# A change to a kernel

A Trainium2 kernel in raw Bass. Each change is traced through the code before it is run; then its result is given, and at the end why.

## The inputs

From the reference program:

~~~python
D_MODEL = 2048
BATCH = 1
SEQ = 256
DEPTH = 1
DEC_BATCH = 8
DEC_SEQ = 4
PAST_LEN = 256
PAGE_SIZE = 128
N_HEADS = 16
HEAD_DIM = 128
N_KV_HEADS = 4
GROUP = N_HEADS // N_KV_HEADS
IDX_HEADS = 16
IDX_DIM = 128
TOPK_MAX = 256
ROPE_THETA = 10000.0
Q_BLOCK = 128
POOL_WINDOWS = (2, 4, 8, 16)
N_POOL_GROUPS = 4
POOL_GROUP_DIM = 256
D_POOL = N_POOL_GROUPS * POOL_GROUP_DIM
POOL_OUT_DIM = D_MODEL // N_POOL_GROUPS
POOL_STATE = max(POOL_WINDOWS) - 1
PEER_HEADS = 8
PEER_N_KEYS = 128
PEER_N_EXPERTS = PEER_N_KEYS * PEER_N_KEYS
PEER_D_KEY = 256
PEER_HALF = PEER_D_KEY // 2
PEER_TOPK = 16
TOK_BLOCK = 128
EPS = 1e-6
Q_COLS = N_HEADS * HEAD_DIM
KV_COLS = N_KV_HEADS * HEAD_DIM
IDXQ_COLS = IDX_HEADS * IDX_DIM
W_IN_COLS = Q_COLS + 2 * KV_COLS + IDXQ_COLS + IDX_DIM + IDX_HEADS + D_POOL + 2 * D_MODEL
kernel_name = 'dsa_pool_peer_adaln_hybrid_step'
_drawn_inputs = setup_inputs
def setup_inputs(seed: int = 0) -> dict:
    key = jax.random.key(seed)
    ks = jax.random.split(key, 24)
    f32 = jnp.float32
    n_pages = PAST_LEN // PAGE_SIZE
    n_used = DEC_BATCH * n_pages
    n_pool = n_used + (n_used + 3) // 4
    def nrm(k, shape, s=1.0):
        return jax.random.normal(k, shape, f32) * s
    page_table = jax.random.permutation(ks[0], n_pool)[:n_used].reshape(DEC_BATCH, n_pages).astype(jnp.int32)
    return {
        'x_prompt': nrm(ks[1], (BATCH, SEQ, D_MODEL)),
        'x_sample': nrm(ks[2], (DEC_BATCH, DEC_SEQ, D_MODEL)),
        'cache_k': nrm(ks[3], (n_pool, PAGE_SIZE, N_KV_HEADS, HEAD_DIM)),
        'cache_v': nrm(ks[4], (n_pool, PAGE_SIZE, N_KV_HEADS, HEAD_DIM)),
        'cache_idx_k': nrm(ks[5], (n_pool, PAGE_SIZE, IDX_DIM)),
        'state_pool': nrm(ks[6], (DEC_BATCH, POOL_STATE, D_POOL)),
        'page_table': page_table,
        'c_prompt': nrm(ks[7], (BATCH, D_MODEL)),
        'c_sample': nrm(ks[8], (DEC_BATCH, D_MODEL)),
        'norm1_g': 1.0 + nrm(ks[9], (D_MODEL,), 0.02),
        'norm2_g': 1.0 + nrm(ks[10], (D_MODEL,), 0.02),
        'w_mod': nrm(ks[11], (D_MODEL, 6 * D_MODEL), D_MODEL ** -0.5),
        'b_mod': nrm(ks[12], (6 * D_MODEL,), 0.02),
        'w_in': nrm(ks[13], (D_MODEL, W_IN_COLS), D_MODEL ** -0.5),
        'q_norm_g': 1.0 + nrm(ks[14], (HEAD_DIM,), 0.02),
        'k_norm_g': 1.0 + nrm(ks[15], (HEAD_DIM,), 0.02),
        'w_attn_proj': nrm(ks[16], (Q_COLS, D_MODEL), Q_COLS ** -0.5),
        'w_pool': nrm(ks[17], (N_POOL_GROUPS, POOL_GROUP_DIM, POOL_OUT_DIM), POOL_GROUP_DIM ** -0.5),
        'pool_scale': 1.0 + nrm(ks[18], (D_MODEL,), 0.02),
        'w_out': nrm(ks[19], (D_MODEL, D_MODEL), D_MODEL ** -0.5),
        'w_peer_q': nrm(ks[20], (D_MODEL, PEER_HEADS * PEER_D_KEY), D_MODEL ** -0.5),
        'peer_keys': nrm(ks[21], (PEER_HEADS, 2, PEER_N_KEYS, PEER_HALF), PEER_HALF ** -0.5),
        'peer_u': nrm(ks[22], (PEER_N_EXPERTS, D_MODEL), D_MODEL ** -0.5),
        'peer_v': nrm(ks[23], (PEER_N_EXPERTS, D_MODEL), PEER_HEADS ** -0.5),
    }
def setup_inputs(seed=0):
    import zlib
    import numpy as np
    out = dict(_drawn_inputs(seed))
    spreads = {}
    factors = {'norm1_g': 3.067,
     'norm2_g': 20.24,
     'q_norm_g': 23.706,
     'k_norm_g': 7.846,
     'pool_scale': 4.703}
    for name, (base, spread) in spreads.items():
        noise = np.random.default_rng([zlib.crc32(name.encode()), seed]).standard_normal(out[name].shape)
        drawn = base * np.exp(spread * noise) if base else spread * noise
        out[name] = __import__('jax').numpy.asarray(drawn.astype(out[name].dtype))
    for name, factor in factors.items():
        out[name] = (out[name] * factor).astype(out[name].dtype)
    return out
~~~

## The kernel

This version passes the check below. Parts that the changes do not touch are left out, as marked.

~~~python
import math
from contextlib import ExitStack, contextmanager
import numpy as np
import concourse.bass as bass
from concourse import mybir
F32 = mybir.dt.float32
BF16 = mybir.dt.bfloat16
F32R = mybir.dt.float32r
I32 = mybir.dt.int32
U32 = mybir.dt.uint32
ALU = mybir.AluOpType
ACT = mybir.ActivationFunctionType
AX = mybir.AxisListType
P = 128
D = 2048
KT = D // P
TP = 256
NB, NT = 8, 4
TS = NB * NT
T = TP + TS
TILES = [(0, 128), (128, 128), (256, 32)]
HQ, HK, GR = 16, 4, 4
PAST = 256
LS = PAST + NT
# ... lines 25 to 36 left out
EARLY = 8
# ... lines 38 to 69 left out
def constants():
# ... lines 71 to 80 left out
    mix = np.zeros((P, MIX), f)
# ... lines 82 to 89 left out
    q = np.arange(TS)
    s = np.arange(LS)
    mix[0:TS, M_SMASK:M_SMASK + LS] = np.where(s[None] > PAST + (q % NT)[:, None], NEG, 0.0)
    r = np.arange(P)
    for b in range(NB):
        hit = (q[:, None] == NT * b + (r % NT)[None]) & ((r % 32) < 16)[None]
        mix[0:TS, M_REP + P * b:M_REP + P * (b + 1)] = hit
    for h in range(16):
        mix[h, M_E16 + NT * h:M_E16 + NT * (h + 1)] = 1.0
    for k in range(64):
        mix[k, M_DT + k % NT] = 1.0
    return keep, mix
M_ROT, M_COS, M_SIN, M_CNT, M_TRI, M_SMASK, M_REP, M_E16, M_DT = (
    0, 128, 416, 704, 768, 896, 1156, 2180, 2244)
MIX = 2248
def layer_kernel(nc, x_p, x_s, cache_k, cache_v, cache_ik, state, ptab, c_p, c_s, norm1_g, norm2_g,
# ... lines 106 to 109 left out
    NPOOL = cache_k.shape[0]
    class Map:
        def __init__(self, at):
            self.at = at
        def __call__(self, name, shape, dt=F32):
            n = int(np.prod(shape[1:])) * (2 if dt == BF16 else 4)
            n = -(-n // 32) * 32
            t = nc.alloc_sbuf_tensor_at(name, list(shape), dt, offset=self.at)
            self.at += n
            return t
        def skip(self, n):
            at = self.at
            self.at += n
            return Map(at)
# ... lines 124 to 127 left out
    x_at = top.at
    X = top("X", [P, KT, T])
    h_at = top.at
# ... lines 131 to 135 left out
    n_x = top("n_x", [P, TS])
    norm_at = top.at
    n_s, n_v, n_y, n_t = (top(f"n_{c}", [P, T]) for c in "svyt")
    top.at = norm_at + 4 * 1152
    free_at = top.at
    mix = top("mix", [P, MIX])
    s_at = top.at
    S1 = top("S1", [P, KT, T])
    s2_at = top.at
    S2 = top("S2", [P, KT, T])
    s3_at = top.at
    S3 = top("S3", [P, KT, T])
    ring_at = top.at
# ... lines 149 to 152 left out
    kv_at = top.at
    kTt = top("kTt", [P, HK, T])
# ... lines 155 to 158 left out
    tmp_at = top.at
    END = 229368
    assert END - tmp_at >= 17424, END - tmp_at
    m = Map(h_at)
    XTOK = [m("xtok0", [P, D]), m("xtok1", [P, D])]
    m = Map(tmp_at)
    XTOK.append(m("xtok2", [P, D]))
    VA, VB, CT_ = m("VA", [98, P]), m("VB", [48, P]), m("CT_", [P, KT, NC])
    CSIL = m("CSIL", [P, KT, NC])
# ... lines 168 to 180 stand in the diff
    smb = m("smb", [TS, LS])
    m = Map(s3_at)
    MB = m("MB", [P, 2, TP])
    QG = m("QG", [P, GR, T])
    VG = m("VG", [P, 2, P])
    E4 = m("E4", [P, GR, TP])
    PT = m("PT", [P, 2, GR, P])
    st1, st2 = m("st1", [P, GR]), m("st2", [P, GR])
# ... lines 189 to 192 left out
    IKB = [m(f"IKB{n}", [P, LS]) for n in range(2)]
    IQB = [m(f"IQB{n}", [P, 64]) for n in range(2)]
    RL = [m(f"RL{n}", [64, LS]) for n in range(2)]
    WZ = m("WZ", [64, 288])
    SSC = m("SSC", [TS, LS])
    smx = m("smx", [TS, 8])
    m = Map(s3_at + 2048)
    KTB = m("KTB", [P, HK, LS])
    QSB = [m(f"QSB{n}", [P, HK, 32]) for n in range(2)]
    EN = m("EN", [P, LS])
# ... lines 203 to 206 left out
    assert m.at <= s3_at + 18432
# ... lines 208 to 212 left out
    PNEW = Map(kv_at + 9216)("PNEW", [P, CT, TS])
# ... lines 214 to 223 left out
    m.at = max(m.at, tmp_at)
    SG = [m(f"SG{n}", [P, T]) for n in range(2)]
    og = m("og", [P, TS])
# ... lines 227 to 245 left out
    slots_at = END - 5 * 576 - 40
# ... lines 247 to 252 left out
    assert tmp_at + 8192 <= slots_at
# ... lines 254 to 279 left out
    m.at = v_at
# ... lines 281 to 297 left out
    bank = [ctx.enter_context(nc.psum_tensor(f"bank{n}", [P, 512], F32)) for n in range(8)]
# ... lines 299 to 303 left out
    gemm_done, gemm_evac = sem("gemm_done"), sem("gemm_evac")
# ... lines 305 to 309 left out
    rot_done, qk_std, rope_done = sem("rot_done"), sem("qk_std"), sem("rope_done")
# ... lines 311 to 364 left out
    EB = 16 * EARLY
# ... lines 366 to 372 left out
    def _(sp):
# ... lines 374 to 378 left out
        with sp.Fori(1, 12) as i:
            for u in range(4):
                sp.wait_ge(gemm_done, 4 * i + u - 3)
                sp.dma_start(ring[u][:], w_mod_v[:, :, bass.ds((4 * i + u) * 256, 256)]).then_inc(wload[u], 16)
# ... lines 383 to 409 left out
        sp.wait_ge(rope_done, ROPES)
        sp.wait_ge(pages_in, 16)
        def sequence_pages(b):
            if b >= 2:
                sp.wait_ge(so_done, b - 1)
            for n in range(2):
                at = bass.ds(sp.value_load(pages[0:1, 2 * b + n:2 * b + n + 1], min_val=0, max_val=NPOOL - 1), 1)
                sp.dma_start(kpg[b % 2][:, n], cache_k[at].rearrange("a s h d -> (a s) (h d)")).then_inc(kvp_in[b % 2], 16)
                sp.dma_start(vpg[b % 2][:, n], cache_v[at].rearrange("a s h d -> (a s) (h d)")).then_inc(kvp_in[b % 2], 16)
# ... lines 419 to 458 left out
        sp.dma_start(S2[:], s_dram[KT:2 * KT].rearrange("k p t -> p k t")).then_inc(ga_back, 16)
# ... lines 460 to 466 left out
        sp.wait_ge(gemm_evac, U_OUT + 16)
# ... lines 468 to 471 left out
        def early_out(i, t):
            sp.wait_ge(gelu_done, 2 * i + t + 2)
            dst = e_dram[bass.ds(2 * i + t, 1)].rearrange("a p t -> (a p) t")
            sp.dma_start(dst, EACT[t % 2][:]).then_inc(e_out[t % 2], 16)
        with sp.Fori(0, 2 * EARLY - 1) as i:
            for n in range(2):
# ... lines 478 to 485 stand in the diff
        def weights(i):
            sp.dma_start(GH[:].rearrange("p c j t -> p c (j t)"),
                         g_dram[:, :, bass.ds(4 * i, 4)].rearrange("c p j t -> p c (j t)")).then_inc(g_in, 16)
# ... lines 489 to 494 stand in the diff
        sp.wait_ge(g_out[0], 16 * (GBODIES + 2))
        sp.wait_ge(g_out[1], 16 * (GBODIES + 1))
        weights(0)
        for jj in range(4):
            values(1, jj, jj)
        with sp.Fori(1, FULL) as i:
            for jj in range(4):
                sp.wait_ge(u_turned, EB + 16 * i + 4 * jj - 12 + 1)
                sp.dma_start(UB[jj][:], u_v[bass.ds(4 * i + jj, 1)].rearrange("a i d -> (a i) d")).then_inc(u_in[jj], 16)
# ... lines 504 to 509 left out
        for n in range(2):
            sp.wait_ge(e_out[n], 16 * (2 * EARLY + 1))
        def scored(i):
            sp.wait_ge(aj_done, 4 * i + 1)
            weights(i)
            sp.dma_start(EA[:], e_dram[bass.ds(4 * i - 4 * FULL, 4)].rearrange("j p t -> p j t")).then_inc(ea_in, 16)
# ... lines 516 to 527 left out
    def _(pool):
        pool.dma_start(XTOK[0][:], x_p[0, 0:128]).then_inc(x_in, 16)
        pool.dma_start(XTOK[1][:], x_p[0, 128:256]).then_inc(x_in, 16)
        pool.dma_start(XTOK[2][0:TS], x_s.rearrange("b t d -> (b t) d")).then_inc(x_in, 16)
# ... lines 532 to 536 left out
        pool.dma_start(mix[:], mix_d).then_inc(mix_in, 16)
# ... lines 538 to 543 left out
        for n in range(PAGES):
            page.append(pool.value_load(pages[0:1, n:n + 1], min_val=0, max_val=NPOOL - 1))
            pool.dma_start(IPG[:, n], cache_ik[bass.ds(page[n], 1)].rearrange("a s d -> (a s) d")).then_inc(ipg_in, 16)
# ... lines 547 to 550 left out
        before = split_of(U_PROJ)
# ... lines 552 to 559 left out
        with pool.Fori(0, 2 * EARLY) as i:
# ... lines 561 to 580 left out
    def _(pe):
        mm, turn = nc.tensor.matmul, nc.tensor.transpose
# ... lines 583 to 585 left out
        def product(unit, out, lhs, rhs, steps):
            for k in range(steps):
                last = mm(out, lhs(k), rhs(k), start=(k == 0), stop=(k == steps - 1))
            return last
        def split_gemm(unit, i, x_hi, x_lo, rows=P, quarters=None):
            pe.wait_ge(w_lo, split_of(unit) + 1 + i)
            pe.wait_ge(gemm_evac, unit - 3 + i)
            n = chunk_of(split_of(unit)) % 4
            out = bank[unit % 4][:, 0:T]
            for k in range(KT):
                if quarters is not None and k % 4 == 0:
                    pe.wait_ge(in_lo, quarters + k // 4 + 1)
                mm(out, WH[n][:, k], x_hi[:, k], start=(k == 0), stop=False)
                mm(out, WH[n][:, k], x_lo[:, k], start=False, stop=False)
                last = mm(out, WL[n][:, k], x_hi[:, k], start=False, stop=(k == KT - 1))
            last.then_inc(gemm_done, 1)
        def from_h(unit, i=0, quarters=None):
            split_gemm(unit, i, XH, HL, quarters=quarters)
# ... lines 604 to 626 left out
        with pe.Fori(1, 12) as i:
            for u in range(4):
                pe.wait_ge(wload[u], 16 * i + 16)
                pe.wait_ge(gemm_evac, 4 * i + u - 3)
                product(u, bank[u][0:NC, 0:256], lambda k: CSIL[:, k], lambda k: ring[u][:, k], KT).then_inc(gemm_done, 1)
        pe.wait_ge(gemm_evac, 48)
# ... lines 633 to 637 left out
        for k in range(KT):
            if k % 4 == 0:
                pe.wait_ge(sq_done, k // 4 + 1)
            last = mm(bank[6][:, 0:T], ones, H[:, k], start=(k == 0), stop=(k == KT - 1))
        last.then_inc(ssq_done, 1)
        pe.wait_ge(mix_in, 16)
        def rotary(r, unit, normed, i=0):
# ... lines 645 to 651 stand in the diff
        from_h(U_IK, quarters=0)
        from_h(U_IK + 1)
        rotary(0, U_IK, False)
        for u in range(4):
            from_h(U_K + u)
# ... lines 657 to 674 left out
        pe.wait_ge(rope_done, 21)
# ... lines 676 to 679 left out
        mm(bank[7][0:64, 0:TS], mix[0:16, M_E16:M_E16 + 64], iwT[0:16, TP:T], start=True, stop=True).then_inc(wz_mm, 1)
        def turn_out(n):
# ... lines 682 to 685 left out
            for g in range(1 if which == 2 else 4):
                src = (kTt[:, g], vTt[:, g], ikT[:])[which]
                last = turn(bank[7][0:nt, 128 * g:128 * (g + 1)], src[:, t0:t0 + nt], ident)
            last.then_inc(kv_turned, 1)
        def sum_heads(b):
            pe.wait_ge(sl_relu, b + 1)
            mm(bank[6][0:TS, 0:LS], WZ[:, 32 * b:32 * (b + 1)], RL[b % 2][:], start=(b == 0), stop=(b == NB - 1))\
                .then_inc(ssc_mm, 1)
        for b in range(NB):
# ... lines 695 to 709 left out
            mm(bank[5][0:64, 0:LS], IQB[b % 2][:], IKB[b % 2][:], start=True, stop=True)\
# ... lines 711 to 714 left out
        for n in range(8):
# ... lines 716 to 720 left out
            for a in range(4):
                last = mm(bank[4 + 2 * tt + a // 2][:, 256 * (a % 2):256 * (a % 2 + 1)],
                          S1[:, 4 * h + a, 128 * tt:128 * (tt + 1)], ikT[:, 0:TP], start=True, stop=True)
# ... lines 724 to 729 left out
        pe.wait_ge(rope_done, ROPES)
# ... lines 731 to 755 left out
        for b in range(NB):
# ... lines 757 to 778 left out
            turn(bank[7][0:NT, 256:384], EN[:, PAST:LS], ident).then_inc(sp_turned, 1)
            pe.wait_ge(sp_copied, b + 1)
            for g in range(4):
                o = bank[4][:, 16 * g:16 * (g + 1)]
                for n in range(2):
                    mm(o, vpg[b % 2][:, n, 128 * g:128 * (g + 1)], PTB[:, n, 32 * g:32 * g + 16], start=(n == 0), stop=False)
                last = mm(o, VNB[0:NT, 128 * g:128 * (g + 1)], PTN[0:NT, 32 * g:32 * g + 16], start=False, stop=True)
# ... lines 786 to 793 left out
        pe.wait_ge(gemm_evac, U_P + 8)
# ... lines 795 to 798 left out
        for a in range(8):
            last = turn(bank[4 + a // 4][0:TS, 128 * (a % 4):128 * (a % 4 + 1)], PNEW[:, a], ident)
# ... lines 801 to 806 left out
        for u in range(16):
            g = u // 4
            pe.wait_ge(gemm_evac, U_POOL + u - 3)
# ... lines 810 to 819 left out
        pe.wait_ge(gemm_evac, U_OUT)
        def add_square(u, i=0, **kw):
            pe.wait_ge(sq_done, 4 + u + 1 + i)
            return mm(bank[6][:, 0:T], ones, H[:, bass.ds(i + u, 1)].rearrange("p a t -> p (a t)"), **kw)
# ... lines 824 to 838 left out
        pe.wait_ge(gemm_evac, U_PQ + 16)
        pe.wait_ge(keys_copied, 1)
        def early_turn(i, c):
            if c % 4 == 0:
                pe.wait_ge(eu_in[c // 4 % 2], 16 * i + 16 * (c // 8 + 1))
            pe.wait_ge(ut_lo, 8 * i + max(c - 3, 0) + 1)
            for k in range(4):
                f = 4 * (c % 4) + k
                last = turn(bank[c % 4][:, 128 * k:128 * (k + 1)], EUB[c // 4 % 2][:, 128 * f:128 * (f + 1)], ident)
            last.then_inc(u_turned, 1)
        def early_score(i, c):
            pe.wait_ge(ut_lo, 8 * i + c + 2)
            if c % 4 == 0:
                pe.wait_ge(gelu_done, 2 * i + max(c // 4 - 1, 0) + 1)
            out = bank[4 + c // 4 % 2][:, 0:T]
            for k in range(4):
                f = 4 * (c % 4) + k
                for n, (w, x) in enumerate(((EUTH, HH), (EUTH, HL), (EUTL, HH))):
# ... lines 857 to 864 stand in the diff
                for c in range(8):
                    early_step(i, 8 * first + c)
        def key_scores(tt):
            t0, nt = TILES[tt]
            for half in range(2):
                if tt or half:
                    pe.wait_ge(psc_copied, 2 * tt + half)
                for a in range(8):
                    last = mm(bank[6 + a // 4][0:nt, 128 * (a % 4):128 * (a % 4 + 1)], S1[:, 8 * half + a, t0:t0 + nt],
# ... lines 874 to 878 left out
            pe.wait_ge(psc_copied, 2 * min(tt + 2, len(TILES)))
            for n, src in enumerate((ei, ej, wv)):
                flat = src[0:nt].rearrange("t h k -> t (h k)") if n == 2 else src[0:nt]
                last = turn(bank[6][:, 128 * n:128 * n + nt], flat, ident[0:nt, 0:nt])
            last.then_inc(sl_turned, 1)
# ... lines 884 to 889 stand in the diff
        slots(0)
        early_units(4, 1)
        pe.wait_ge(slot_copied, 3)
        key_scores(2)
        early_units(5, 3)
# ... lines 895 to 899 left out
        def lay_out(i, n):
            pe.wait_ge(oh_ready, 16 * i + n + 1)
            pe.wait_ge(gh_copied, 16 * i + n + 1)
            par = n % 2
            out = bank[6 + par][:].rearrange("p (t j) -> p t j", t=4)
            for t in range(4):
                for k in range(3):
                    last = mm(out[:, t], OA[par][:, t // 2, :, t % 2], OBp[par][k][:, t // 2, :, t % 2],
# ... lines 908 to 914 left out
        for c in range(4):
            lay_out(0, 16 * GBODIES + 2 * c)
            lay_out(0, 16 * GBODIES + 2 * c + 1)
            for n in range(2):
                early_step(0, EB - 8 + 2 * c + n)
        pe.wait_ge(gh_copied, T // 4 + 2)
        def turn_u(i, b):
# ... lines 922 to 924 left out
            pe.wait_ge(ut_lo, EB + 16 * i + max(b - 3, 0) + 1)
# ... lines 926 to 929 left out
        def score(i, b):
            jj, q = b // 4, b % 4
            pe.wait_ge(ut_lo, EB + 16 * i + b + 2)
            if q == 0:
                pe.wait_ge(gelu_done, 4 * EARLY + 4 * i + max(jj - 1, 0) + 1)
            out = bank[4 + jj % 2][:, 0:T]
            for k in range(4):
                f = 4 * q + k
                for n, (w, x) in enumerate(((UTH, HH), (UTH, HL), (UTL, HH))):
                    last = mm(out, w[b % 4][:, k], x[:, f], start=(f + n == 0), stop=(f == KT - 1 and n == 2))
            last.then_inc(s_blk, 1)
        def mix_values(i, scored=False, a_hi=AH, a_lo=AL):
            def products(m_, tiles):
                c0 = 128 * (m_ % 8)
                out = bank[6 + m_ % 2][:, 0:T]
                for jj in tiles:
                    vh, vl = (x[m_ // 8][jj][:, c0:c0 + 128] for x in (VH, VL))
                    mm(out, vh, a_hi[jj][:], start=(jj == 0), stop=False)
                    mm(out, vh, a_lo[jj][:], start=False, stop=False)
                    last = mm(out, vl, a_hi[jj][:], start=False, stop=(jj == 3))
# ... lines 950 to 987 left out
        with pe.Fori(0, EARLY // 2) as i:
# ... lines 989 to 1000 left out
    def _(act):
# ... lines 1002 to 1004 left out
        run = nc.scalar.activation
        def evac(unit, out, src, func=ACT.Copy, **kw):
            act.wait_ge(gemm_done, unit + 1)
            run(out, src, func, **kw).then_inc(gemm_evac, 1)
# ... lines 1009 to 1013 left out
        for tt, (t0, nt) in enumerate(TILES):
            for q in range(4):
                act.wait_ge(x_turned, n + 1)
                run(X[:, 4 * q:4 * q + 4, t0:t0 + nt],
                    bank[4 + n % 2][:].rearrange("p (a t) -> p a t", a=4)[:, :, 0:nt], ACT.Copy).then_inc(x_copied, 1)
                n += 1
        act.wait_ge(v_turned, 1)
        run(VEC[:], bank[6][:, 0:146], ACT.Copy).then_inc(v_copied, 1)
        with act.Fori(1, 12) as i:
            for u in range(4):
                act.wait_ge(gemm_done, 4 * i + u + 1)
                run(MROW[0:NC, bass.ds((4 * i + u) * 256, 256)], bank[u][0:NC, 0:256], ACT.Copy).then_inc(gemm_evac, 1)
        def root_mean_square(n):
            act.wait_ge(ssq_done, n + 1)
            run(n_s[:], bank[6][:, 0:T], ACT.Sqrt, bias=eps, scale=1.0 / D).then_inc(std_done, 1)
        def weight_hi(n, i=0):
            c = chunk_of(n)
            act.wait_ge(wload[c % 4], 16 * (c // 4 + 1) + 4 * i)
            run(WH[c % 4][:], RAW[c % 4][:], ACT.Copy).then_inc(w_hi, 1)
        def ahead(unit, i=0):
            if split_of(unit) + 2 < split_of(U_END):
                weight_hi(split_of(unit) + 2, i)
        def input_hi(out, src, normed=None):
            for q in range(4):
                if normed is not None:
                    act.wait_ge(norm_done, 4 * normed + q + 1)
                run(out[:, 4 * q:4 * q + 4], src[:, 4 * q:4 * q + 4], ACT.Copy).then_inc(in_hi, 1)
        def gate(unit, tile, i=0):
            act.wait_ge(gemm_done, unit + 1 + i)
            act.wait_ge(sf_out[tile % 2], 8 * (tile - tile % 2) + 16 + 8 * i)
            run(SF[tile % 2][:], bank[unit % 4][:, 0:T], ACT.Sigmoid).then_inc(gemm_evac, 1)
            act.wait_ge(gemm_evac, unit + 1 + i)
            act.dma_start(s_dram[bass.ds(tile + i, 1)].rearrange("a p t -> (a p) t"), SF[tile % 2][:])\
# ... lines 1047 to 1050 left out
        root_mean_square(0)
        weight_hi(0)
        weight_hi(1)
        act.wait_ge(x_out, 16)
        input_hi(XH, H, 0)
# ... lines 1056 to 1070 stand in the diff
        evac(U_IK + 1, iwT[:], bank[(U_IK + 1) % 4][0:16, 0:T], scale=IW_SCALE)
        for u in range(4):
            raw_unit(1 + u, U_K + u, VEC[:, 97:98])
            if u:
                root_mean(u)
# ... lines 1076 to 1083 left out
        def stage_out(n):
# ... lines 1085 to 1097 left out
            run(src[0:nt, 0:w], bank[7][0:nt, 0:w], ACT.Copy).then_inc(kv_staged, 1)
# ... lines 1099 to 1102 left out
        run(iwN[:], bank[7][:, 0:32].rearrange("p (a b) -> p a b", a=2), ACT.Copy).then_inc(iw_done, 1)
        gate(U_G1, G1)
        for b in range(NB):
# ... lines 1106 to 1108 left out
            run(IKB[b % 2][:, 0:PAST], bank[4][:, 0:256], ACT.Copy).then_inc(ikb_done, 1)
            if b == 0:
                act.wait_ge(rope_done, 21)
            run(IQB[b % 2][:].rearrange("p (h t) -> p h t", h=HQ), S1[:, :, TP + NT * b:TP + NT * (b + 1)], ACT.Copy)\
                .then_inc(ikb_done, 1)
            run(IKB[b % 2][:, PAST:LS], ikT[:, TP + NT * b:TP + NT * (b + 1)], ACT.Copy).then_inc(ikb_done, 1)
# ... lines 1115 to 1121 left out
            run(RL[b % 2][:], bank[5][0:64, 0:LS], ACT.Relu).then_inc(sl_relu, 1)
# ... lines 1123 to 1137 left out
        with act.Fori(0, 2) as i:
            for k in range(2):
                act.wait_ge(ao_done, 4 * i + 2 * k + 1)
                run(VG[:], vN[:, :, bass.ds(256 * i + 128 * k, 128)], ACT.Copy).then_inc(ag_ready, 1)
                for tt in range(2):
# ... lines 1143 to 1145 left out
                    for a in range(4):
                        last = run(E4[:, a, 0:S], E4[:, a, 0:S], ACT.Exp, bias=st1[:, a:a + 1], scale=ATT_SCALE,
# ... lines 1148 to 1150 left out
                    for sb in range(tt + 1):
                        act.wait_ge(pt_turned, 6 * i + 3 * k + tt + sb + 1 + 1)
                        act.wait_ge(ao_done, step + 1)
                        run(PT[:, sb], bank[6 - sb][:].rearrange("p (a t) -> p a t", a=4), ACT.Copy).then_inc(pt_copied, 1)
                    gate(U_G3 + 2 * k + tt, G3 + 2 * k + tt, 4 * i)
        for b in range(NB):
# ... lines 1157 to 1164 left out
            run(KTB[:, :, PAST:LS], kTt[:, :, TP + NT * b:TP + NT * (b + 1)], ACT.Copy).then_inc(sk_copied, 1)
            act.wait_ge(sal_max, b + 1)
            run(EN[:], bank[6][:, 0:LS], ACT.Exp, bias=sb1[:], scale=ATT_SCALE, accum_out=sb2[:]).then_inc(sal_exp, 1)
# ... lines 1168 to 1171 left out
            run(VNB[:], bank[5][0:NT, :], ACT.Copy)
            run(PTN[:], bank[7][0:NT, 256:384], ACT.Copy)
            run(PTB[:], bank[7][:, 0:256].rearrange("p (n r) -> p n r", n=2), ACT.Copy).then_inc(sp_copied, 1)
# ... lines 1175 to 1177 left out
        for u in range(8):
# ... lines 1179 to 1181 left out
            run(PA[:, u, NPRE:PADP], b_[:, 0:TP], ACT.Copy)
            run(PNEW[:, u], b_[:, TP:T], ACT.Copy)
            run(PA[:, u, PADP:PADT].rearrange("p (b s) -> p b s", b=NB)[:, :, NPRE:PADS],
                b_[:, TP:T].rearrange("p (b t) -> p b t", b=NB), ACT.Copy).then_inc(gemm_evac, 1)
        for n in range(2):
            act.wait_ge(st_turned, n + 1)
            for a in range(4):
                last = run(PA[:, 4 * n + a, PADP:PADT].rearrange("p (b s) -> p b s", b=NB)[:, :, 0:NPRE],
                           bank[4 + n][:, 120 * a:120 * (a + 1)].rearrange("p (b s) -> p b s", b=NB), ACT.Copy)
            last.then_inc(st_copied, 1)
        act.wait_ge(ps_turned, 1)
        run(PST[0:NPRE, 0:512], bank[6][0:NPRE, :], ACT.Copy)
        run(PST[0:NPRE, 512:1024], bank[7][0:NPRE, :], ACT.Copy).then_inc(ps_staged, 1)
        act.wait_ge(ps_turned, 2)
        act.wait_ge(ps_out, 16 * (NB + 1))
        run(PST[0:TS, 0:512], bank[4][0:TS, :], ACT.Copy)
        run(PST[0:TS, 512:1024], bank[5][0:TS, :], ACT.Copy).then_inc(ps_staged, 1)
# ... lines 1199 to 1202 left out
        for u in range(16):
            evac(U_POOL + u, S3[:, u], bank[(U_POOL + u) % 4][:, 0:T], scale=VEC[:, 130 + u:131 + u])
        act.wait_ge(gemm_done, U_POOL)
        input_hi(AOH, S1)
# ... lines 1207 to 1209 left out
        with act.Fori(0, 4) as i:
            for u in range(4):
                ahead(U_OUT + u, 4 * i)
                act.wait_ge(gemm_evac, U_OUT + u + 1 + 4 * i)
                at = bass.ds(4 * i + u, 1)
                run(H[:, at], X[:, at], ACT.Square).then_inc(sq_done, 1)
        root_mean_square(1)
        input_hi(HH, H, 1)
        def peer_query(u, i=0):
            act.wait_ge(gemm_done, U_PQ + u + 1 + 4 * i)
            run(S1[:, bass.ds(4 * i + u, 1)].rearrange("p a t -> p (a t)"), bank[(U_PQ + u) % 4][:, 0:T], ACT.Copy).then_inc(gemm_evac, 1)
# ... lines 1221 to 1224 left out
        for u in range(12, 16):
            ahead(U_PQ + u)
            act.wait_ge(gemm_done, U_PQ + u + 1)
            run(S1[:, u], bank[(U_PQ + u) % 4][:, 0:T], ACT.Copy).then_inc(gemm_evac, 1)
        act.wait_ge(keys_turned, 1)
        for n in range(4):
            last = run(KEYT[:, 4 * n:4 * n + 4], bank[4 + n][:].rearrange("p (a k) -> p a k", a=4), ACT.Copy)
        last.then_inc(keys_copied, 1)
        def early_hi(i, c):
            act.wait_ge(u_turned, 8 * i + c + 2)
            act.wait_ge(ut_lo, 8 * i + max(c - 1, 0) + 1)
            act.wait_ge(s_blk, 8 * i + max(c - 3, 0) + 1)
            src = bank[c % 4][:].rearrange("p (k i) -> p k i", k=4)
            run(EUT[c % 2][:], src, ACT.Copy)
            run(EUTH[c % 4][:], src, ACT.Copy).then_inc(ut_hi, 1)
        def early_gelu(i, t):
            act.wait_ge(s_blk, 8 * i + 4 * t + 5)
# ... lines 1242 to 1249 stand in the diff
                early_gelu(i, c // 4)
        def early_units(first, count):
            with act.Fori(0, count) as i:
                for c in range(8):
                    early_step(i, 8 * first + c)
        def key_scores(tt):
            nt = TILES[tt][1]
            for half in range(2):
# ... lines 1258 to 1260 left out
                for n in range(2):
                    a = 8 * half + 4 * n
                    last = run(SS[0:nt, a:a + 4], bank[6 + n][0:nt].rearrange("p (a k) -> p a k", a=4), ACT.Copy)
# ... lines 1264 to 1268 left out
        def slots(tt):
            t0, nt = TILES[tt]
            act.wait_ge(sl_turned, tt + 1)
            for n, out in enumerate((IB, JB, GF)):
                run(out[:, t0:t0 + nt], bank[6][:, 128 * n:128 * n + nt], ACT.Copy).then_inc(slot_copied, 1)
# ... lines 1274 to 1279 stand in the diff
        exponentials(0)
        slots(0)
        early_units(4, 1)
        key_scores(2)
# ... lines 1284 to 1290 left out
        def lay_out(i, n):
            act.wait_ge(oh_used, 16 * i + n + 3)
            t0 = 4 * n % GTOK
            run(GCH[n // 8 % 2][:, :, t0:t0 + 4].rearrange("p j t -> p t j"),
                bank[6 + n % 2][:].rearrange("p (t j) -> p t j", t=4), ACT.Copy).then_inc(gh_copied, 1)
        def chunk_out(i, n, chunk):
            act.wait_ge(gh_copied, 16 * i + n + 3)
            act.dma_start(g_dram[bass.ds(chunk, 1)].rearrange("a p j t -> p (a j) t"), GCH[n // 8 % 2][:])\
# ... lines 1299 to 1309 left out
        for c in range(4):
# ... lines 1311 to 1314 left out
            for n in range(2):
                early_step(0, EB - 8 + 2 * c + n)
        act.wait_ge(g_out[1], 16 * (GBODIES + 1))
        def expert_hi(i, b):
            act.wait_ge(u_turned, EB + 16 * i + b + 2)
            act.wait_ge(s_blk, EB + 16 * i + max(b - 3, 0) + 1)
            run(UTH[b % 4][:], bank[b % 4][:].rearrange("p (k i) -> p k i", k=4), ACT.Copy).then_inc(ut_hi, 1)
        def gelu(i, jj):
            act.wait_ge(s_blk, EB + 16 * i + 4 * jj + 5)
            act.wait_ge(aj_done, 4 * i + max(jj - 1, 0) + 1)
            run(gt[jj % 2][:], bank[4 + jj % 2][:, 0:T], ACT.Gelu).then_inc(gelu_done, 1)
        def value_hi(i, h, jj):
# ... lines 1327 to 1329 left out
            act.wait_ge(e_out[jj % 2], 16 * (2 * EARLY + 1))
            run(VH[h][jj][:], VRAW[h][jj][:], ACT.Copy).then_inc(v_hi, 1)
# ... lines 1332 to 1351 left out
        def scored_hi(i, h):
            for jj in range(4):
                act.wait_ge(vv_in[h][jj], 16 * i + 16)
                act.wait_ge(o_done, 16 * i - 8 + 8 * h + 1)
                run(VH[h][jj][:], VRAW[h][jj][:], ACT.Copy).then_inc(v_hi, 1)
# ... lines 1357 to 1361 left out
        for tt, (t0, nt) in enumerate(TILES):
# ... lines 1363 to 1365 left out
            for n in range(2):
                last = run(YS[tt % 2][0:nt, 512 * n:512 * (n + 1)], bank[n][0:nt, :], ACT.Copy)
            last.then_inc(y_act, 1)
    @block.vector
    def _(dve):
        v = nc.vector
        ch = Chain(dve, dve_ch)
# ... lines 1373 to 1376 left out
        def inverse_root(s_, var_ps, inv_n, va, y, t):
            ch(v.tensor_scalar(va, var_ps, inv_n, EPS, ALU.mult, ALU.add))
            ch(v.reciprocal(y, s_))
            ch(v.tensor_tensor(t, y, y, ALU.mult))
            ch(v.tensor_tensor(t, t, va, ALU.mult))
            ch(v.tensor_scalar(t, t, -0.5, 1.5, ALU.mult, ALU.add))
            ch(v.tensor_tensor(y, y, t, ALU.mult))
        dve.wait_ge(c_silu, 1)
        v.tensor_tensor(CSIL[:], CT_[:], bank[7][:, 0:NC * KT].rearrange("p (k c) -> p k c", c=NC), ALU.mult).then_inc(c_silu, 1)
# ... lines 1386 to 1395 left out
        def norm(n, hi, quarter):
            m0 = 48 * n
            ch(v.tensor_scalar(AM[:], MOD[:, m0 + 16:m0 + 32], 1.0, None, ALU.add))
            ch(v.tensor_tensor(AM[:], AM[:], b3(VEC[:, 98 + 16 * n:114 + 16 * n].unsqueeze(2), [P, KT, NC]), ALU.mult))
            dve.wait_ge(std_done, n + 1)
            inverse_root(n_s[:], bank[6][:, 0:T], 1.0 / D, n_v[:], n_y[:], n_t[:])
            for q in range(4):
                k4 = slice(4 * q, 4 * q + 4)
                ch(v.tensor_tensor(H[:, k4], X[:, k4], b3(n_y[:].unsqueeze(1), [P, 4, T]), ALU.mult))
                for k in range(4 * q, 4 * q + 4):
                    v.tensor_scalar(H[:, k, 0:TP], H[:, k, 0:TP], AM[:, k, 0:1], MOD[:, m0 + k, 0:1], ALU.mult, ALU.add)
                hs = H[:, k4, TP:T].rearrange("p k (b t) -> p k b t", b=NB)
                ch(v.tensor_tensor(hs, hs, b3(AM[:, k4, 1:NC].unsqueeze(3), [P, 4, NB, NT]), ALU.mult))
                v.tensor_tensor(hs, hs, b3(MOD[:, m0 + 4 * q:m0 + 4 * q + 4, 1:NC].unsqueeze(3), [P, 4, NB, NT]), ALU.add)\
                    .then_inc(norm_done, 1)
                if q:
                    input_lo(quarter + q - 1, HL, H, hi, q - 1)
            input_lo(quarter + 3, HL, H, hi, 3)
# ... lines 1414 to 1442 stand in the diff
        v.tensor_tensor(WZ[:].rearrange("p (b c) -> p b c", b=NB)[:, :, 0:NT],
                        bank[7][0:64, 0:TS].rearrange("p (b t) -> p b t", b=NB),
                        b3(mix[0:64, M_DT:M_DT + NT].unsqueeze(1), [64, NB, NT]), ALU.mult).then_inc(wz_done, 2)
        dve.wait_ge(ssc_mm, NB)
        v.tensor_tensor(SSC[:], bank[6][0:TS, 0:LS], mix[0:TS, M_SMASK:M_SMASK + LS], ALU.add).then_inc(ssc_read, 1)
# ... lines 1448 to 1454 left out
        ch(v.tensor_scalar(SSC[:], SSC[:], -2e38, NEG, ALU.is_gt, ALU.mult))
        ch(v.tensor_tensor(smb[:], SSC[:], mix[0:TS, M_SMASK:M_SMASK + LS], ALU.add))
        for tt in range(2):
            if tt:
                ch(v.memset(MB[:, 1, 0:128], 0.0))
            ch(v.tensor_copy(MB[:, tt, 128 * tt:128 * (tt + 1)], mix[:, M_TRI:M_TRI + P]))
        ch(v.memset(MB[:, 0, 128:256], NEG))
        for n in range(8):
            h, tt = n // 2, n % 2
            dve.wait_ge(il_done, n + 1)
            for q in range(2):
                last = v.scalar_tensor_tensor(out=E4[:, 2 * q:2 * q + 2],
                                              in0=bank[4 + 2 * tt + q][:].rearrange("p (a s) -> p a s", a=2),
                                              scalar=0.0, in1=b3(iwN[:, tt, 4 * h + 2 * q:4 * h + 2 * q + 2].unsqueeze(2), [P, 2, TP]),
                                              op0=ALU.max, op1=ALU.mult)
# ... lines 1470 to 1477 left out
                ch(v.match_replace(MB[:, tt], mx8[:, tt], MB[:, tt], TAKEN))
        ch(v.tensor_scalar(MB[:], MB[:], -2e38, NEG, ALU.is_gt, ALU.mult))
        for tt in range(2):
            ch(v.tensor_tensor(MB[:, tt, 128 * tt:128 * (tt + 1)], MB[:, tt, 128 * tt:128 * (tt + 1)],
# ... lines 1482 to 1491 stand in the diff
                dve.wait_ge(al_done, 4 * i + 2 * k + 1)
                v.tensor_copy(QG[:], S2[:, bass.ds(8 * i + 4 * k, 4)]).then_inc(ag_ready, 1)
                for tt in range(2):
                    S = 128 * (tt + 1)
# ... lines 1496 to 1507 left out
                    v.tensor_scalar(st1[:], st1[:], -ATT_SCALE, None, ALU.mult).then_inc(al_shift, 1)
                    dve.wait_ge(al_exp, step + 1)
                    ch(v.reciprocal(st2[:], st2[:]))
                    v.tensor_tensor(E4[:, :, 0:S], E4[:, :, 0:S], b3(st2[:].unsqueeze(2), [P, GR, S]), ALU.mult).then_inc(al_prob, 1)
                    dve.wait_ge(ao_done, step + 1 + 1)
                    v.tensor_copy(S1[:, bass.ds(8 * i + 4 * k, 4), 128 * tt:128 * (tt + 1)],
# ... lines 1514 to 1517 left out
        for b in range(NB):
            if b >= 2:
                dve.wait_ge(sal_done, b - 1)
            v.tensor_copy(QSB[b % 2][:, :, 0:16].rearrange("p g (h t) -> p g h t", h=4),
                          S2[:, :, TP + NT * b:TP + NT * (b + 1)].rearrange("p (g h) t -> p g h t", g=4)).then_inc(sq_ready, 1)
            dve.wait_ge(sal_done, b + 1)
            ch(v.tensor_reduce(sb2[:], bank[6][:, 0:LS], AX.X, ALU.max))
            v.tensor_scalar(sb1[:], sb2[:], -ATT_SCALE, None, ALU.mult).then_inc(sal_max, 1)
            dve.wait_ge(sal_exp, b + 1)
            ch(v.reciprocal(sb1[:], sb2[:]))
            v.tensor_scalar(EN[:], EN[:], sb1[:], None, ALU.mult).then_inc(sal_prob, 1)
            dve.wait_ge(so_done, b + 1)
            v.tensor_copy(S1[:, :, TP + NT * b:TP + NT * (b + 1)],
# ... lines 1531 to 1533 left out
        dve.wait_ge(gemm_evac, U_P + 8)
        for n, (dst, src) in enumerate(((PB, PA), (PC, PB), (PB, PC), (PC, PB))):
# ... lines 1536 to 1542 left out
            ch(v.tensor_scalar(o_p[:, :, 16:TP], dst[:, cs, NPRE + 16:PADP], 1.0 / w, None, ALU.mult))
            ch(v.tensor_tensor(o_p[:, :, 0:16], dst[:, cs, NPRE:NPRE + 16],
                               b3(mix[:, M_CNT + 16 * n:M_CNT + 16 * (n + 1)].unsqueeze(1), [P, 2, 16]), ALU.mult))
            ch(v.tensor_tensor(o_p, o_p, PA[:, cs, NPRE:PADP], ALU.subtract))
            for c in range(c0, c0 + 2):
                d_s = dst[:, c, PADP:PADT].rearrange("p (b s) -> p b s", b=NB)[:, :, NPRE:PADS]
                a_s = PA[:, c, PADP:PADT].rearrange("p (b s) -> p b s", b=NB)[:, :, NPRE:PADS]
                last = v.scalar_tensor_tensor(out=POOLED[:, c, TP:T].rearrange("p (b t) -> p b t", b=NB), in0=d_s,
                                              scalar=1.0 / w, in1=a_s, op0=ALU.mult, op1=ALU.subtract)
# ... lines 1552 to 1554 left out
        for q in range(4):
            input_lo(4 + q, AOL, S1, AOH, q)
        dve.wait_ge(gb_back, 16)
        dve.wait_ge(gemm_evac, U_PROJ)
        v.tensor_tensor(S3[:], S3[:], GBS[:], ALU.mult).then_inc(gb_used, 1)
# ... lines 1560 to 1562 left out
        with ch.loop(2, 24) as i:
            for u in range(8):
                dve.wait_ge(gemm_done, U_PROJ + u + 1 + 8 * i)
                dve.wait_ge(gemm_evac, U_PROJ + u + 8 * i)
                s3u = S3[:, bass.ds(8 * i + u, 1)].rearrange("p a t -> p (a t)")
                ch(v.tensor_tensor(SG[u % 2][:], bank[(U_PROJ + u) % 4][:, 0:T],
                                   S2[:, bass.ds(8 * i + u, 1)].rearrange("p a t -> p (a t)"), ALU.mult))
# ... lines 1570 to 1572 left out
                v.tensor_tensor(lo, SG[u % 2][:], hi.bitcast(F32), ALU.subtract).then_inc(gemm_evac, 1)
        dve.wait_ge(x_back, 16)
        with ch.loop(2, 16) as i:
            for u in range(8):
# ... lines 1577 to 1585 left out
                v.tensor_tensor(xu[:, TP:T], xu[:, TP:T], og[:], ALU.add).then_inc(gemm_evac, 1)
        norm(1, HH, 8)
        for tt, (t0, nt) in enumerate(TILES):
# ... lines 1589 to 1630 left out
            v.tensor_tensor(wv[s_], wv[s_], b3(s8[s_].unsqueeze(2), [nt, PH, PK]), ALU.mult).then_inc(pw_done, 1)
# ... lines 1632 to 1648 left out
        with ch.loop(T // 8, 2) as i:
            for par in range(2):
                dve.wait_ge(oh_used, 2 * i + par + 1)
                at = bass.ds(8 * i + 4 * par, 4)
# ... lines 1653 to 1659 left out
        def expert_lo(i, b):
            dve.wait_ge(ut_hi, EB + 16 * i + b + 1)
# ... lines 1662 to 1671 left out
        def weigh_new(i, jj):
            dve.wait_ge(gelu_done, 4 * EARLY + 4 * i + jj + 2)
# ... lines 1674 to 1684 left out
        def add_outputs(i, par=None, first=True, following=True):
# ... lines 1686 to 1756 left out
~~~

## The check

Each version is built for the chip and then run in the instruction-level simulator with its race detector on. The run must end, and the outputs must be finite and agree with the reference within bounds. A version can fail by a data race, a semaphore race, a deadlock, NaN or inf, wrong values, a read of memory that it has not written, or a refusal by the build. The simulator fills memory that was never written with NaN and refuses most reads of bytes that still belong to an earlier tile.

## Change 1, to the kernel above

~~~diff
--- before.py
+++ after.py
@@ -168,13 +168,14 @@
     CTOK = Map(kv_at)("CTOK", [NC, D])
     MROW = Map(s_at)("MROW", [NC, 6 * D])
     m = Map(tmp_at)
-    raw = [m(f"raw{n}", [P, T]) for n in range(2)]
+    raw = [m(f"raw{n}", [P, T]) for n in range(4)]
     sq = [m(f"sq{n}", [P, T]) for n in range(2)]
     qks = [m(f"qks{n}", [P, T]) for n in range(2)]
     ra, rb_ = m("ra", [P, T]), m("rb_", [P, T])
     rv, ry, rt = m("rv", [P, T]), m("ry", [P, T]), m("rt", [P, T])
     stage = m("stage", [P, 512])
     iwN = m("iwN", [P, 2, 16])
+    assert m.at <= END
     m = Map(tmp_at)
     kpg = [m(f"kpg{n}", [P, 2, 512]) for n in range(2)]
     vpg = [m(f"vpg{n}", [P, 2, 512]) for n in range(2)]
@@ -478,8 +479,6 @@
                 sp.wait_ge(u_turned, 8 * i + 4 * (n + 1) + 1)
                 sp.dma_start(EUB[n][:], u_v[bass.ds(2 * i + 4 * FULL + 2 + n, 1)].rearrange("a i d -> (a i) d")).then_inc(eu_in[n], 16)
                 early_out(i, n)
-        for n in range(2):
-            early_out(0, 4 * EARLY - 2 + n)
         def values(h, jj, tile):
             sp.dma_start(VRAW[h][jj][:], v_v[bass.ds(tile, 1), :, h * D // 2:(h + 1) * D // 2]
                          .rearrange("a i d -> (a i) d")).then_inc(vv_in[h][jj], 16)
@@ -489,6 +488,8 @@
         sp.wait_ge(slots_done, 5)
         for jj in range(4):
             sp.dma_start(UB[jj][:], u_v[jj]).then_inc(u_in[jj], 16)
+        for n in range(2):
+            early_out(0, 4 * EARLY - 2 + n)
         sp.wait_ge(s_blk, EB + 1)
         for jj in range(4):
             values(0, jj, jj)
@@ -645,7 +646,7 @@
             pe.wait_ge(gemm_evac, unit + 1 + i)
             if r:
                 pe.wait_ge(rope_done, r - 1 + i)
-            last = mm(bank[4 + r % 2][:, 0:T], mix[:, M_ROT:M_ROT + 128], raw[r % 2][:], start=True, stop=True)
+            last = mm(bank[4 + r % 2][:, 0:T], mix[:, M_ROT:M_ROT + 128], raw[r % 4][:], start=True, stop=True)
             if normed:
                 last = mm(bank[6 + r % 2][:, 0:T], ones, sq[r % 2][:], start=True, stop=True)
             last.then_inc(rot_done, 1)
@@ -857,8 +858,8 @@
                     last = mm(out, w[c % 4][:, k], x[:, f], start=(f + n == 0), stop=(f == KT - 1 and n == 2))
             last.then_inc(s_blk, 1)
         def early_step(i, c):
-            if not isinstance(i, int) or c + 2 < EB:
-                early_turn(i, c + 2)
+            if not isinstance(i, int) or c + 3 < EB:
+                early_turn(i, c + 3)
             early_score(i, c)
         def early_units(first, count):
             with pe.Fori(0, count) as i:
@@ -884,6 +885,7 @@
         key_scores(0)
         early_turn(0, 0)
         early_turn(0, 1)
+        early_turn(0, 2)
         early_units(0, 2)
         key_scores(1)
         early_units(2, 2)
@@ -1056,15 +1058,19 @@
         def raw_unit(r, unit, g=None, i=0):
             ahead(unit, i)
             act.wait_ge(gemm_done, unit + 1 + i)
-            if r:
-                act.wait_ge(rope_done, r - 1 + i)
+            if r > 3:
+                act.wait_ge(rope_done, r - 3 + i)
             if g is not None:
+                if r > 1:
+                    act.wait_ge(rot_done, r - 1 + i)
                 run(sq[r % 2][:], bank[unit % 4][:, 0:T], ACT.Square)
-                run(raw[r % 2][:], bank[unit % 4][:, 0:T], ACT.Copy, scale=g).then_inc(gemm_evac, 1)
+                run(raw[r % 4][:], bank[unit % 4][:, 0:T], ACT.Copy, scale=g).then_inc(gemm_evac, 1)
             else:
-                run(raw[r % 2][:], bank[unit % 4][:, 0:T], ACT.Copy).then_inc(gemm_evac, 1)
+                run(raw[r % 4][:], bank[unit % 4][:, 0:T], ACT.Copy).then_inc(gemm_evac, 1)
         def root_mean(r, i=0):
             act.wait_ge(rot_done, r + 1 + i)
+            if r > 1:
+                act.wait_ge(rope_done, r - 1 + i)
             run(qks[r % 2][:], bank[6 + r % 2][:, 0:T], ACT.Sqrt, bias=eps, scale=1.0 / 128).then_inc(qk_std, 1)
         raw_unit(0, U_IK)
         ahead(U_IK + 1)
@@ -1242,8 +1248,8 @@
             act.wait_ge(e_out[t % 2], 16 * i + 16 * (t // 2) + 16)
             run(EACT[t % 2][:], bank[4 + t % 2][:, 0:T], ACT.Gelu).then_inc(gelu_done, 1)
         def early_step(i, c):
-            if not isinstance(i, int) or c + 2 < EB:
-                early_hi(i, c + 2)
+            if not isinstance(i, int) or c + 3 < EB:
+                early_hi(i, c + 3)
             if c % 8 == 4:
                 early_gelu(i, c // 4 - 1)
             if c % 8 == 7:
@@ -1274,6 +1280,7 @@
         key_scores(0)
         early_hi(0, 0)
         early_hi(0, 1)
+        early_hi(0, 2)
         early_units(0, 2)
         key_scores(1)
         early_units(2, 2)
@@ -1414,29 +1421,31 @@
         norm(0, XH, 0)
         dve.wait_ge(mix_in, 16)
         cos, sin = mix[:, M_COS:M_COS + T], mix[:, M_SIN:M_SIN + T]
-        def rotate(par, out, done):
-            ch(v.tensor_tensor(ra[:], raw[par][:], cos, ALU.mult))
+        def rotate(r, out, done):
+            par = r % 2
+            ch(v.tensor_tensor(ra[:], raw[r % 4][:], cos, ALU.mult))
             ch(v.tensor_tensor(rb_[:], bank[4 + par][:, 0:T], sin, ALU.mult))
             last = v.tensor_tensor(out, ra[:], rb_[:], ALU.add)
             if done:
                 last.then_inc(rope_done, 1)
             else:
                 ch(last)
-        def rotate_normed(par, out):
+        def rotate_normed(r, out):
+            par = r % 2
             inverse_root(qks[par][:], bank[6 + par][:, 0:T], 1.0 / 128, rv[:], ry[:], rt[:])
-            rotate(par, ra[:], False)
+            rotate(r, ra[:], False)
             v.tensor_tensor(out, ra[:], ry[:], ALU.mult).then_inc(rope_done, 1)
         dve.wait_ge(rot_done, 1)
         rotate(0, ikT[:], True)
         for u in range(4):
             dve.wait_ge(qk_std, u + 1)
             dve.wait_ge(rope_done, u + 1)
-            rotate_normed((1 + u) % 2, kTt[:, u])
+            rotate_normed(1 + u, kTt[:, u])
         with ch.loop(2, 16) as i:
             for u in range(8):
                 dve.wait_ge(rot_done, 6 + u + 8 * i)
                 dve.wait_ge(rope_done, 5 + u + 8 * i)
-                rotate((5 + u) % 2, S1[:, bass.ds(8 * i + u, 1)].rearrange("p a t -> p (a t)"), True)
+                rotate(5 + u, S1[:, bass.ds(8 * i + u, 1)].rearrange("p a t -> p (a t)"), True)
         dve.wait_ge(rope_done, 21)
         ch(v.memset(WZ[:], 0.0))
         dve.wait_ge(wz_mm, 1)
@@ -1482,10 +1491,9 @@
                                mix[:, M_TRI:M_TRI + P], ALU.add))
         with ch.loop(2, 9 * 8) as i:
             for u in range(8):
-                par = (21 + u) % 2
                 dve.wait_ge(qk_std, 4 + u + 1 + 8 * i)
                 dve.wait_ge(rope_done, 21 + u + 8 * i)
-                rotate_normed(par, S2[:, bass.ds(8 * i + u, 1)].rearrange("p a t -> p (a t)"))
+                rotate_normed(21 + u, S2[:, bass.ds(8 * i + u, 1)].rearrange("p a t -> p (a t)"))
         dve.wait_ge(rope_done, ROPES)
         with ch.loop(2, 12) as i:
             for k in range(2):
~~~

### Trace

1. The hunks in order.
- Map at `tmp_at`: `raw` goes from two tiles to four, so `sq`, `qks`, `ra`..`rt`, `stage`, `iwN` move up; an assert is added.
- SP: the two last `early_out` calls move behind `slots_done` and the four `UB` loads.
- PE `rotary`: `raw[r % 4]`.
- PE `early_step`: lookahead 2 becomes 3, with an added `early_turn(0, 2)`.
- ACT `raw_unit` and `root_mean`: waits on `rope_done` and `rot_done` change.
- ACT `early_step`: lookahead 3, with an added `early_hi(0, 2)`.
- DVE: `rotate` and `rotate_normed` take `r`, not a parity.

2. Ring of `raw`. At r = 4, `rope_done >= 1` means rope 0 is done, the last reader of `raw[0]` on DVE, and it followed rotation 0 on PE. At r = 21 the wait is 18, so ropes 0..17 are done and `raw[1]` (r = 17) is free. The DVE bodies step by 8, so `r % 4` holds across trips. Visible users agree on the index. Units use `bank[unit % 4]`; the ACT and PE loop bodies for Q are left out. Closed for the printed lines.

3. `sq[r % 2]` was protected by the old rope wait. Now `rot_done >= r - 1` means rotations 0..r-2 are done, and rotation r-2 is the reader of that `sq`. `qks[r % 2]` is written after `rope_done >= r - 1`, so rope r-2 has read it. Bank 6 + r%2 is protected on PE by `pe.wait_ge(rope_done, r - 1 + i)`. Can these waits form a circle? `root_mean(r)` needs only rope r-2, which needs `root_mean(r-2)`, earlier on ACT. No circle.

4. Early lookahead, counts starting at 1 (`early_score` waits `c + 2` for low part c). `early_turn(c)` waits for low part c-4, which implies hi c-4 has read bank c%4. `early_hi(c)` waits for low part c-2 (`EUT[c % 2]`) and score c-4 (`EUTH[c % 4]`). At c = 2, `ut_lo >= 2` is low part 0, which needs only hi 0. At c = 3 the waits are `ut_lo >= 3` and `s_blk >= 1`. Trip i = 1, c = 10: `eu_in[0] >= 16 + 32`, the load of tile 4. Last: step EB-4 turns EB-1 and steps EB-3..EB-1 turn nothing. The buffers are covered.

5. Does the deeper lookahead hang? On PE, step c issues turn c+3 (needs low c-1) and then score c (needs low c). On ACT, step c issues hi c+3 (needs turn c+3, low c+1, score c-1). Nothing in this needs a later step. Loading tile m needs tile m-2 turned and `early_out(m - 3)`. If m-3 is odd, its gelu is at ACT step 4m-9; if even, at 4m-8. PE first needs tile m at step 4m-3. Low parts must run without waiting on key scores; `pool.Fori(0, 2 * EARLY)` is sixteen trips, eight blocks each, but its body is left out. No printed line closes a cycle.

6. SP move. The loop ends with `early_out` of tile 29. Now `UB` loads may start while tiles 30 and 31 are still being turned, scored and laid out. Before, gelu 31 was awaited first. Whether `UB` shares bytes with `EUB`, `EACT` or the one-hots rests on lines left out; `slots_done` 5 is the only wait printed. This stays open.

7. Space at `tmp_at`, in bytes: `raw` 4 x 1152 = 4608; `sq` to 6912; `qks` to 9216; `ra`, `rb_` to 11520; `rv`, `ry`, `rt` to 14976; `stage` to 17024; `iwN` to 17152. The kernel asserts at least 17424 bytes to END, so the new assert holds.

8. Fitting below END is not the only demand, since the map is restarted at `tmp_at`: `kpg` 2 x 4096 = 8192, `vpg` to 16384, then `smb = m("smb", [TS, LS])`, 260 x 4 = 1040 bytes, at 16384..17424 on partitions 0..31. Formerly `stage` was 12672..14720 and `iwN` 14720..14848, both below `smb`. Now `iwN` at 17024..17152 lies wholly inside `smb`, columns 160..191, and `stage` from 16384 to 17024 covers `smb` columns 0..159.

9. Do the lifetimes meet? ACT writes `iwN` from bank 7 (`iw_done`) before its sample loop over b. DVE, after `ssc_mm` NB, runs `ch(v.tensor_tensor(smb[:], SSC[:], ...))`. Only then comes `for n in range(8)` with `in1=b3(iwN[:, tt, 4 * h + 2 * q:...])`. So DVE overwrites the 32 weights on partitions 0..31 and then reads them as `iwN`. All three accesses sit on printed lines. The write of `iwN` precedes the relus on ACT, the relus feed `sum_heads`, and that feeds `ssc_mm`, so this collision is ordered: not a race, but a read of another tensor's data on every schedule.

10. What are the bytes? `smb` there is 0 where a past key was taken and NEG where not, so weights are 0 or NEG. Would this alter the output? Prompt length is 256 and TOPK_MAX is 256, so if the omitted rounds take all 256 columns, `MB` ends as the causal mask whatever the scores. The damage to numbers may therefore be hidden; the clobbered read itself is not. The check refuses most reads of bytes that belong to another tile, and bytes last written under the name `smb` are read as `iwN`.

11. `stage` against `smb`. `stage_out` writes up to 512 columns for K and V, and an outgoing DMA reads them. The Trainium skill says DMA ordering comes only from the full completion semaphore. Whether the last wide tiles have left before DVE writes `smb` depends on the order of `turn_out` calls, left out. If late, it is a data race, or K/V values land in the mask that decode attention reads.

12. Weighing. Ring indices, waits and lookahead close. Certain on every schedule is the move of `iwN` under `smb`, read after being overwritten. Possible besides are a race on `stage` and one from the earlier `UB` loads. The likely first failure is the read of `iwN` holding `smb` data; a race report is next, wrong values after that. A pass remains conceivable only if the checker tolerates the alias and the selection hides it.

Verdict before the run: it reads memory that it has not written, or goes out of bounds (chance of passing: 13 in 100).

### Result

The version read memory that it had not written, or went out of bounds.

~~~text
RuntimeError: Attempt to read data for sbuf tensor iwN_109 (id: 66) accessed memory that's potentially conflicting with
  - smb_114 (line 117, 
~~~

## Trying a fix

Steps 8 and 9 found it: the message's reader is `iwN_109`, and `smb_114` owns the conflicting bytes; the rest is cut. A repair must recover the 2304 bytes `raw` gained. `rv` and `rt` can reuse `ra` and `rb_`, which also takes `stage` off `smb`.

~~~diff
--- before.py
+++ after.py
@@ -173,5 +173,6 @@
     qks = [m(f"qks{n}", [P, T]) for n in range(2)]
     ra, rb_ = m("ra", [P, T]), m("rb_", [P, T])
-    rv, ry, rt = m("rv", [P, T]), m("ry", [P, T]), m("rt", [P, T])
+    ry = m("ry", [P, T])
+    rv, rt = ra, rb_
     stage = m("stage", [P, 512])
     iwN = m("iwN", [P, 2, 16])
~~~

`stage` returns to 12672..14720 and `iwN` to 14720..14848, below `smb` at 16384. In `rotate_normed`, `rv` and `rt` are dead when `inverse_root` ends, its last operation is chained, and only `ry` is read later; each next unit waits on `rope_done` before rewriting the pair. The ring of four stays. Left-out uses of `rv` or `rt`, and the earlier `UB` loads left open in step 6, are the remaining risks; a pass is likelier than not. Chance of passing: 77 in 100.

The patched version passed the check.

The pass confirms that `iwN` and `stage` lie below `smb` and that the reused tiles are accepted; the patched version was not run on a chip. The patch cures the fault, keeps the change whole and gives up separate scratch. "must recover the 2304 bytes" is false: 17152 - 16384 = 768 suffice. `assert m.at <= END` still misses `smb`; it should compare with `tmp_at + 16384`. Whether left-out lines use `rv` or `rt` cannot be read here; the pass shows only that the check found no fault from the reuse.

## Why change 1 failed

The deciding rule is the check's: most reads of bytes that still belong to another tile are refused, and this one was. Before the change nothing but distance protected these lines: `iwN` ended 1536 bytes below `smb`, and no printed assert compared the two maps.

A chip would read mask values as indexer weights in those rows. Whether outputs change is not run, and the rounds are left out.

The trace in hindsight. The forecast before the first run was right. Steps 8 and 9 decided it; the sums 17024, 17152, 16384 and 17424 recount correctly. Step 4 is false at "c = 10: `eu_in[0] >= 16 + 32`": the wait stands under `c % 4 == 0`, so c = 10 has none; c = 8 at i = 1 waits for 48, for tile 4. Step 3's "`root_mean(r)` needs only rope r-2" is false as well: its first line waits for `rot_done` at r + 1, so it also needs rotation r, which in turn waits for rope r-2 and for the evacuation that `raw_unit(r)` makes earlier on ACT; no circle follows. Step 5 leans on the left-out Pool body, step 6 on left-out placements of `UB`, step 11 on the left-out order of `turn_out`. Step 10's hidden damage is a guess about left-out rounds. The patched version keeps the earlier `UB` loads and the lookahead, so the check accepts both there. It removes the `stage` overlap of step 11, so that race is neither shown nor refuted by a run.

To carry over. When a tile in one address map grows, recompute that tile and every later tile of that map against every other map that covers the same bytes, wherever it starts, and compare lifetimes on each new overlap; an assert against the end of memory does not cover this.
